# A change to a kernel

A Trainium2 kernel in Tile for eight cores. Each change is traced through the code before it is run; then its result is given, and at the end why.

## The inputs

From the reference program:

~~~python
D_MODEL = 1024
BATCH = 1
SEQ = 256
DEPTH = 1
DEC_BATCH = 1
DEC_SEQ = 2048
PAST_LEN = 128
D_MIX = D_MODEL
HEAD_DIM = 64
N_Q_HEADS = (D_MIX // 2) // HEAD_DIM
N_KV_HEADS = 2
Q_PER_KV = N_Q_HEADS // N_KV_HEADS
D_ATTN = N_Q_HEADS * HEAD_DIM
D_KV = N_KV_HEADS * HEAD_DIM
D_LRU = D_MIX - D_ATTN
N_LRU_BLOCKS = 8
LRU_BLOCK = D_LRU // N_LRU_BLOCKS
LRU_C = 8.0
CONV_W = 4
CONV_PAD = (2, 1)
D_IN = D_ATTN + 2 * D_KV + 2 * D_LRU
D_FF = 4 * D_MODEL
GRID_W = 64
ROPE_HALF = HEAD_DIM // 2
ROPE_THETA = 10000.0
Q_BLOCK = 128
EPS = 1e-6
kernel_name = "hymba_rglru_axial_gqa_encoder"
_drawn_inputs = setup_float32
def setup_float32(seed: int = 0) -> dict:
    key = jax.random.key(0)
    ks = jax.random.split(key, 20)
    f32 = jnp.float32
    def nrm(k, shape, scale):
        return jax.random.normal(k, shape, f32) * scale
    a0 = jax.random.uniform(ks[12], (DEPTH, 2, D_LRU), f32, minval=0.9, maxval=0.999)
    return {
        "x_prompt": nrm(ks[0], (BATCH, SEQ, D_MODEL), 1.0),
        "x_sample": nrm(ks[1], (DEC_BATCH, DEC_SEQ, D_MODEL), 1.0),
        "norm_mix_g": 1.0 + nrm(ks[2], (DEPTH, D_MODEL), 0.02),
        "w_in": nrm(ks[3], (DEPTH, D_MODEL, D_IN), D_MODEL ** -0.5),
        "q_norm_g": 1.0 + nrm(ks[4], (DEPTH, HEAD_DIM), 0.02),
        "k_norm_g": 1.0 + nrm(ks[5], (DEPTH, HEAD_DIM), 0.02),
        "conv_w": nrm(ks[6], (DEPTH, CONV_W, D_LRU), CONV_W ** -0.5),
        "conv_b": nrm(ks[7], (DEPTH, D_LRU), 0.01),
        "lru_wa": nrm(ks[8], (DEPTH, 2, N_LRU_BLOCKS, LRU_BLOCK, LRU_BLOCK), LRU_BLOCK ** -0.5),
        "lru_ba": nrm(ks[9], (DEPTH, 2, D_LRU), 0.01),
        "lru_wx": nrm(ks[10], (DEPTH, 2, N_LRU_BLOCKS, LRU_BLOCK, LRU_BLOCK), LRU_BLOCK ** -0.5),
        "lru_bx": nrm(ks[11], (DEPTH, 2, D_LRU), 0.01),
        "lru_lambda": jnp.log(a0) - jnp.log1p(-a0),
        "w_out": nrm(ks[13], (DEPTH, D_MIX, D_MODEL), D_MIX ** -0.5),
        "norm_mlp_g": 1.0 + nrm(ks[14], (DEPTH, D_MODEL), 0.02),
        "w_up": nrm(ks[15], (DEPTH, D_MODEL, D_FF), D_MODEL ** -0.5),
        "w_down": nrm(ks[16], (DEPTH, D_FF, D_MODEL), D_FF ** -0.5),
        "norm_final_g": 1.0 + nrm(ks[17], (D_MODEL,), 0.02),
    }
def setup_float32(seed=0):
    import zlib
    import numpy as np
    out = dict(_drawn_inputs(seed))
    spreads = {}
    factors = {'norm_mix_g': 4.647,
     'q_norm_g': 8.0,
     'k_norm_g': 8.0,
     'lru_ba': 36.691,
     'lru_bx': 33.948,
     'norm_mlp_g': 10.885,
     'norm_final_g': 8.213,
     'conv_b': 6.241}
    for name, (base, spread) in spreads.items():
        noise = np.random.default_rng([zlib.crc32(name.encode()), seed]).standard_normal(out[name].shape)
        drawn = base * np.exp(spread * noise) if base else spread * noise
        out[name] = __import__('jax').numpy.asarray(drawn.astype(out[name].dtype))
    for name, factor in factors.items():
        out[name] = (out[name] * factor).astype(out[name].dtype)
    return out
def setup_inputs():
    return {k: jnp.asarray(v).astype(jnp.bfloat16) for k, v in setup_float32(0).items()}
~~~

## The kernel

This version passes the check below.

~~~python
import numpy as np
import ml_dtypes
import concourse.bass as bass
import concourse.tile as tile
from concourse import mybir
from concourse.libnrt import PhysicalAddress, logical_to_physical_core_id, get_dma_mask_from_physical
BF = mybir.dt.bfloat16
F32 = mybir.dt.float32
ALU = mybir.AluOpType
AF = mybir.ActivationFunctionType
X = mybir.AxisListType.X
ALL8 = ("core_a", "core_b", "hbm")
GROUPS = [list(range(8))]
EPS = 1e-6
GC0 = 0.7978845608028654
GC1 = 0.044715
def input_shard_spec():
    return {
        "x_prompt": (None, ALL8, None),
        "x_sample": (None, ALL8, None),
        "conv_w": (None, None, ALL8),
        "conv_b": (None, ALL8),
        "lru_wa": (None, None, ALL8, None, None),
        "lru_wx": (None, None, ALL8, None, None),
        "lru_ba": (None, None, ALL8),
        "lru_bx": (None, None, ALL8),
        "lru_lambda": (None, None, ALL8),
    }
def _rope_tables():
    inv = (10000.0 ** (-np.arange(0, 32, 2, dtype=np.float32) / 32)).astype(np.float32)
    cos = np.zeros((8, 128, 3, 64), np.float32)
    sin = np.zeros((8, 128, 3, 64), np.float32)
    for core in range(8):
        for a in range(3):
            t = np.arange(128)
            pos = core * 256 + a * 128 + t if a < 2 else core * 32 + t % 32
            ar = (pos // 64).astype(np.float32)[:, None] * inv
            ac = (pos % 64).astype(np.float32)[:, None] * inv
            cos[core, :, a] = np.concatenate([np.cos(ar), np.cos(ar), np.cos(ac), np.cos(ac)], 1)
            sin[core, :, a] = np.concatenate([-np.sin(ar), np.sin(ar), -np.sin(ac), np.sin(ac)], 1)
    return np.concatenate([cos.reshape(8, 128, 192), sin.reshape(8, 128, 192)], 2)
def kernel(tc, ins, outs):
    nc = tc.nc
    bf = ml_dtypes.bfloat16
    rope_d = nc.inline_tensor(_rope_tables(), name="rope_tab")
    eye_d = nc.inline_tensor(np.eye(128, dtype=np.float32).astype(bf), name="eye_tab")
    cm = (np.arange(128)[:, None] % 32 == np.arange(128)[None, :] % 32).astype(np.float32)
    msk_d = nc.inline_tensor(cm.astype(bf), name="msk_tab")
    w_in = ins["w_in"][0]
    w_out = ins["w_out"][0]
    w_up = ins["w_up"][0]
    w_dn = ins["w_down"][0]
    xs_d = ins["x_sample"][0]
    xp_d = ins["x_prompt"][0]
    MP = tc.sbuf_pool(name="mem", bufs=1)
    M = MP.__enter__()
    p_sp = tc.psum_pool(name="p_sp", bufs=3, reuse_waits="tile")
    PSP = p_sp.__enter__()
    p_mm = tc.psum_pool(name="p_mm", bufs=1, reuse_waits="tile")
    PMM = p_mm.__enter__()
    def sp_t(dt=F32, n=1024):
        return PSP.tile([128, n], dt, name="sp", tag="sp")
    def mm_t(dt=F32, n=512):
        return PMM.tile([128, n], dt, name="mm", tag="mm")
    def acc_t():
        return PMM.tile([128, 512], F32, name="acc", tag="acc")
    K = 1024
    class Region:
        def __init__(self, lo, hi):
            self.lo, self.hi, self.cur = lo, hi, lo
        def __call__(self, name, shape, dt):
            nb = int(np.prod(shape[1:])) * (2 if dt == BF else 4)
            nb = (nb + 31) // 32 * 32
            o = self.cur
            self.cur += nb
            assert self.cur <= self.hi, (name, self.cur, self.hi)
            return M.tile(shape, dt, name=name, offset=o)
    W1 = Region(0, 64 * K)
    W2 = Region(64 * K, 80 * K)
    W3 = Region(80 * K, 144 * K)
    R = Region(144 * K, 207 * K)
    TOP = R
    xs = [R("xs%d" % a, [128, 1024], BF) for a in range(2)]
    ident = R("ident", [128, 128], BF)
    cmod = R("cmod", [128, 128], F32)
    misc = W1("misc", [128, 128], BF)
    small = R("small", [128, 64], F32)
    st = R("st", [128, 32], F32)
    mhalf = R("mhalf", [128, 32], F32)
    xq = R("xq", [128, 256], BF)
    xq4 = R("xq4", [128, 4, 256], BF)
    catA = [R("catA%d" % a, [128, 4, 128], BF) for a in range(2)]
    catP = R("catP", [128, 4, 32], BF)
    catR = R("catR", [128, 4, 288], BF)
    mpad = R("mpad", [128, 4], BF)
    x1a = R("x1a", [128, 1024], F32)
    x1q = R("x1q", [128, 256], F32)
    h2a = R("h2a", [128, 1024], BF)
    h2q = R("h2q", [128, 256], BF)
    h2TA = R("h2TA", [128, 8, 160], BF)
    h2TB = R("h2TB", [128, 8, 128], BF)
    gml = R("gml", [128, 1024], BF)
    gmq = R("gmq", [128, 256], BF)
    aTA = R("aTA", [128, 32, 160], BF)
    late0 = R.cur
    ks = W1("ks", [64, 2, 288], BF)
    vs = W1("vs", [128, 260], BF)
    vps = W1("vps", [128, 130], BF)
    kg = R("kg", [128, 8, 2, 288], BF)
    vg = R("vg", [128, 8, 260], BF)
    vpg = R("vpg", [128, 2, 130], BF)
    qT = [R("qT%d" % a, [128, 8, 128], BF) for a in range(2)]
    qTp = R("qTp", [64, 2, 128], BF)
    pts = [R("pt%d" % i, [128, 2, 2, 256], BF) for i in range(3)]
    late_end = R.cur
    orow = [R("orow%d" % i, [128, 2, 2, 64], BF) for i in range(2)]
    mxs = [R("mx%d" % i, [128, 32], F32) for i in range(4)]
    late1 = R.cur
    win_q = W1("win_q", [128, 8, 512], BF)
    win_y = W1("win_y", [128, 8, 512], BF)
    win_kv = W1("win_kv", [128, 8, 256], BF)
    win_xb = [W1("win_xb%d" % i, [128, 4, 512], BF) for i in range(2)]
    xpr = W1("xpr", [128, 1024], BF)
    rope = W1("rope", [128, 2, 3, 64], F32)
    cosg = W1("cosg", [128, 2, 2, 3, 64], F32)
    gqk = W1("gqk", [128, 2, 64], BF)
    gqf = W1("gqf", [128, 2, 64], F32)
    gmix = W1("gmix", [128, 8], BF)
    gmixf = W1("gmixf", [128, 8], F32)
    hT = [W1("hT%d" % a, [128, 8, n], BF) for a, n in enumerate((128, 128, 32))]
    yf = W1("yf", [128, 4, 288], F32)
    yu = W1("yu", [128, 4, 288], F32)
    rbc = W1("rbc", [128, 288], F32)
    junk = W1("junk", [128, 1024], BF)
    diag = W1("diag", [128, 3, 128], F32)
    onesf = W1("onesf", [128, 128], F32)
    qtmp = [[W2("qt%d%d" % (i, j), [128, 512], F32) for j in range(4)] for i in range(2)]
    ktmp = [W3("kt%d" % j, [128, 384], F32) for j in range(4)]
    krow = W3("krow", [128, 3, 128], BF)
    xbs = W3("xbs", [128, 4, 288], BF)
    gy = W3("gy", [128, 4, 288], BF)
    recr = W3("recr", [128, 4, 288], BF)
    xpd = W3("xpd", [128, 2308], BF)
    xcb = W3("xcb", [128, 2304], BF)
    thr = W3("thr", [128, 2304], F32)
    thi = W3("thi", [128, 2304], F32)
    ev = W3("ev", [128, 2304], F32)
    hbt = W3("hbt", [128, 2304], BF)
    hs = W3("hs", [64, 2304], BF)
    vec = W3("vec", [128, 8], BF)
    vecf = W3("vecf", [128, 8], F32)
    sp_ = W3("sp_", [128, 16], F32)
    wraw = W3("wraw", [128, 2, 64], BF)
    wab = W3("wab", [128, 128], BF)
    wxb = W3("wxb", [128, 128], BF)
    dcw = W3("dcw", [128, 2, 64], BF)
    esum = W3("esum", [128, 2, 64], BF)
    win_r = w_in.rearrange("(k p) n -> p k n", p=128)
    DVE, ACT, POOL, PE = mybir.EngineType.DVE, mybir.EngineType.Activation, mybir.EngineType.Pool, mybir.EngineType.PE
    gate = mybir.DependencyInfo(mybir.DependencyClass.Sync, mybir.DependencyReason.DATA)
    def gated(d, on):
        tc.add_manual_dep(d.ins, on.ins.name, gate, reason="keep the exchanges' DMA rings free")
    ms_ = tc.manual_schedule(engines={POOL, PE, ACT, DVE})
    ms_.__enter__()
    nc.sync.dma_start(out=xs[0][:], in_=xs_d[0:128])
    nc.scalar.dma_start(out=ident[:], in_=eye_d[:, :])
    nc.sync.dma_start(out=xs[1][:], in_=xs_d[128:256])
    nc.scalar.dma_start(out=gmix[:], in_=ins["norm_mix_g"][0].rearrange("(k p) -> p k", p=128))
    nc.sync.dma_start(out=xpr[0:32, :], in_=xp_d)
    nc.scalar.dma_start(out=gqk[:, 1, :], in_=ins["k_norm_g"][0].partition_broadcast(128))
    nc.sync.dma_start(out=win_kv[:], in_=win_r[:, :, 512:768])
    for i in range(2):
        nc.sync.dma_start(out=win_xb[i][:], in_=win_r[:, 4 * i:4 * i + 4, 768:1280])
    nc.gpsimd.dma_start(out=rope[:].rearrange("p a b c -> p (a b c)"), in_=rope_d[bass.ds(nc.gpsimd.partition_id(), 1), :, :].rearrange("o p f -> (o p) f"))
    nc.gpsimd.dma_start(out=gqk[:, 0, :], in_=ins["q_norm_g"][0].partition_broadcast(128))
    for j, nm in ((2, "lru_lambda"), (0, "lru_ba"), (1, "lru_bx")):
        nc.gpsimd.dma_start(out=vec[:, j:j + 1], in_=ins[nm][0].flatten().rearrange("(c o) -> c o", o=1))
    nc.gpsimd.dma_start(out=vec[0:64, 3:4], in_=ins["conv_b"][0].rearrange("(c o) -> c o", o=1))
    nc.gpsimd.dma_start(out=vec[:, 4:6], in_=ins["conv_w"][0].flatten().rearrange("(w x) -> x w", x=128))
    nc.gpsimd.dma_start(out=wraw[:, 0, :], in_=ins["lru_wa"][0].rearrange("d o c e -> (d o c) e"))
    nc.gpsimd.dma_start(out=wraw[:, 1, :], in_=ins["lru_wx"][0].rearrange("d o c e -> (d o c) e"))
    nc.gpsimd.dma_start(out=misc[:], in_=msk_d[:, :])
    nc.vector.memset(mhalf[:], -0.5)
    nc.vector.memset(small[:], 0.0)
    nc.vector.memset(st[:], 0.0)
    nc.scalar.activation(small[:, 63:64], mhalf[:, 0:1], AF.Exp)
    nc.vector.memset(onesf[:], 1.0)
    for a in range(2):
        nc.vector.memset(qT[a][64:128], 0.0)
    nc.vector.memset(vs[:], 1.0)
    nc.vector.memset(vps[:], 1.0)
    nc.vector.memset(wab[:], 0.0)
    nc.vector.memset(wxb[:], 0.0)
    nc.vector.memset(esum[:], 0.0)
    nc.vector.memset(xpd[:, 0:2], 0.0)
    nc.vector.memset(xpd[:, 2048:2052], 0.0)
    nc.vector.memset(xpd[:, 2306:2308], 0.0)
    nc.vector.memset(sp_[:, 7:8], 0.25)
    TN = (128, 128, 32)
    XS = (xs[0][:], xs[1][:], xpr[0:32, :])
    evx = []
    for a in range(3):
        n = TN[a]
        tp = (sp_t if a else mm_t)(BF, 1024)
        for k in range(8):
            nc.tensor.transpose(tp[:, n * k:n * k + n], XS[a][:, 128 * k:128 * k + 128], ident[0:n, 0:n])
        nc.scalar.activation(junk[0:n, :], XS[a], AF.Square, accum_out=st[0:n, 16 + a:17 + a])
        evx.append(nc.vector.tensor_tensor(hT[a][:], tp[:, 0:8 * n].rearrange("p (k q) -> p k q", k=8), gmix[:].unsqueeze(2).to_broadcast([128, 8, n]), op=ALU.mult))
    for i in range(2):
        gated(nc.sync.dma_start(out=win_q[:, 4 * i:4 * i + 4, :], in_=win_r[:, 4 * i:4 * i + 4, 0:512]), evx[i])
    gated(nc.sync.dma_start(out=win_y[:], in_=win_r[:, :, 1280:1792]), evx[2])
    for j in range(1, 4):
        nc.vector.tensor_copy(st[32 * j:32 * j + 32, 18:19], st[0:32, 18:19])
    nc.vector.tensor_scalar(st[:, 0:3], st[:, 16:19], 1.0 / 1024, EPS, op0=ALU.mult, op1=ALU.add)
    nc.vector.tensor_scalar(st[:, 4:7], st[:, 0:3], EPS, None, op0=ALU.mult)
    nc.gpsimd.tensor_tensor(st[:, 12:15], st[:, 0:3], mhalf[:, 0:3], op=ALU.pow)
    for a in range(3):
        nc.vector.tensor_scalar(diag[:, a, :], ident[:], st[:, 12 + a:13 + a], None, op0=ALU.mult)
    def rope_tab(eng, qk):
        if qk == 0:
            eng.tensor_scalar(gqf[:, 0, :], gqk[:, 0, :], 0.125, None, op0=ALU.mult)
        else:
            eng.tensor_copy(gqf[:, 1, :], gqk[:, 1, :])
        eng.tensor_tensor(cosg[:, qk, 0], rope[:, 0], gqf[:, qk, :].unsqueeze(1).to_broadcast([128, 3, 64]), op=ALU.mult)
        gsw = gqf[:, qk, :].rearrange("p (h s e) -> p h s e", h=2, s=2)
        o = cosg[:, qk, 1].rearrange("p a (h s e) -> p a h s e", h=2, s=2)
        i_ = rope[:, 1].rearrange("p a (h s e) -> p a h s e", h=2, s=2)
        for s in range(2):
            eng.tensor_tensor(o[:, :, :, s], i_[:, :, :, s], gsw[:, :, 1 - s].unsqueeze(1).to_broadcast([128, 3, 2, 16]), op=ALU.mult)
    rope_tab(nc.vector, 1)
    rope_tab(nc.gpsimd, 0)
    nc.gpsimd.memset(kg[64:128].bitcast(F32), float(np.array([0x3F803F80], np.uint32).view(np.float32)[0]))
    nc.scalar.activation(sp_[:, 0:1], vec[:, 2:3], AF.Abs)
    nc.scalar.activation(sp_[:, 1:2], sp_[:, 0:1], AF.Exp, scale=-1.0)
    nc.scalar.activation(sp_[:, 2:3], sp_[:, 1:2], AF.Ln, bias=1.0)
    nc.scalar.activation(sp_[:, 15:16], sp_[:, 2:3], AF.Exp)
    def rope_math_parts(eng, src, A, H, ti, a0, t1, t2):
        f = A * H * 64
        v4 = lambda t: t[:, 0:f].rearrange("p (a h e) -> p a h e", a=A, h=H)
        cs = cosg[:, ti, 0, a0:a0 + A].unsqueeze(2).to_broadcast([128, A, H, 64])
        sn = cosg[:, ti, 1, a0:a0 + A]
        for hh in range(2):
            for s in range(2):
                b = 32 * hh + 16 * s
                eng.tensor_tensor(v4(t2)[:, :, :, b:b + 16], src[:, :, :, b + 16 - 32 * s:b + 32 - 32 * s],
                                  sn[:, :, b:b + 16].unsqueeze(2).to_broadcast([128, A, H, 16]), op=ALU.mult)
        yield 0
        eng.tensor_tensor(v4(t1), src, cs, op=ALU.mult)
        yield 1
        eng.tensor_tensor(t1[:, 0:f], t1[:, 0:f], t2[:, 0:f], op=ALU.add)
    def rope_math(*a):
        for _ in rope_math_parts(*a):
            pass
    def rope_ss(src, A, H, a0, sq, sscol):
        AH = A * H
        f = AH * 64
        ss = small[:, sscol:sscol + AH]
        nc.scalar.activation(sq[:, 0:f].rearrange("p (a h e) -> p a h e", a=A, h=H) if A > 1 else sq[:, 0:f], src if A > 1 else src.rearrange("p a h e -> p (a h e)"), AF.Square)
        nc.vector.tensor_reduce(ss, sq[:, 0:f].rearrange("p (h e) -> p h e", e=64), axis=X, op=ALU.add)
        e3 = st[:, 4 + a0:4 + a0 + A].unsqueeze(2).to_broadcast([128, A, H])
        s3 = ss.rearrange("p (a h) -> p a h", a=A)
        nc.vector.scalar_tensor_tensor(s3, s3, 1.0 / 64, e3, op0=ALU.mult, op1=ALU.add)
        nc.gpsimd.tensor_tensor(ss, ss, mhalf[:, 0:AH], op=ALU.pow)
        return ss
    def rope_fin(t1, ss, AH, dst):
        nc.vector.tensor_tensor(dst, t1[:, 0:64 * AH].rearrange("p (h e) -> p h e", e=64), ss.unsqueeze(2).to_broadcast([128, AH, 64]), op=ALU.mult)
    def rope_pool(src, H, a0, tmp, sscol, dst):
        raw, sq, t1, t2 = tmp
        f = H * 64
        ss = small[:, sscol:sscol + H]
        nc.scalar.activation(raw[:, 0:f], src, AF.Copy)
        if H > 2:
            nc.gpsimd.tensor_tensor(sq[:, 0:f], raw[:, 0:f], raw[:, 0:f], op=ALU.mult)
            nc.vector.tensor_reduce(ss, sq[:, 0:f].rearrange("p (h e) -> p h e", e=64), axis=X, op=ALU.add)
        else:
            for h in range(H):
                nc.scalar.activation(sq[:, 64 * h:64 * h + 64], src[:, 64 * h:64 * h + 64], AF.Square, accum_out=small[:, sscol + h:sscol + h + 1])
        nc.gpsimd.tensor_scalar(ss, ss, 1.0 / 64, st[:, 4 + a0:5 + a0], op0=ALU.mult, op1=ALU.add)
        nc.gpsimd.tensor_tensor(ss, ss, mhalf[:, 0:H], op=ALU.pow)
        rope_math(nc.gpsimd, raw[:, 0:f].rearrange("p (a h e) -> p a h e", a=1, h=H), 1, H, 0, a0, t1, t2)
        nc.gpsimd.tensor_tensor(dst, t1[:, 0:f].rearrange("p (h e) -> p h e", e=64), ss.unsqueeze(2).to_broadcast([128, H, 64]), op=ALU.mult)
    pkv = sp_t()
    for a in range(2):
        for k in range(8):
            nc.tensor.matmul(pkv[:, 256 * a:256 * a + 256], hT[a][:, k, :], win_kv[:, k, :], start=(k == 0), stop=(k == 7))
    for k in range(8):
        for j in range(4):
            nc.tensor.matmul(pkv[32 * j:32 * j + 32, 512:768], hT[2][:, k, :], win_kv[:, k, :], start=(k == 0), stop=(k == 7))
    pk3 = pkv[:, 0:768].rearrange("p (a f) -> p a f", f=256)
    pk = pk3[:, :, 0:128].rearrange("p a (h e) -> p a h e", h=2)
    ssk = rope_ss(pk, 3, 2, 0, ktmp[1], 0)
    rope_math(nc.vector, pk, 3, 2, 1, 0, ktmp[2], ktmp[3])
    rope_fin(ktmp[2], ssk, 6, krow[:].rearrange("p a (h e) -> p (a h) e", e=64))
    wq = win_q[:].rearrange("p k (g c d) -> p k c g d", g=2, c=4)
    qrows = [W3("qrow%d" % a, [128, 512], BF) for a in range(3)]
    def q_mm(p, a, k):
        nc.tensor.matmul(p[:], hT[a][:, k, :], wq[:, k], start=(k == 0), stop=(k == 7))
    def q_transpose(a):
        H = 8 if a < 2 else 2
        tq = sp_t(BF, 1024) if a == 0 else mm_t(BF, 1024)
        for g in range(2):
            for c in range(H // 2):
                o = 128 * (g * (H // 2) + c)
                nc.tensor.transpose(tq[0:64, o:o + 128], qrows[a][:, 128 * c + 64 * g:128 * c + 64 * g + 64], ident[:])
        dst = qT[a][0:64].rearrange("p h t -> p (h t)") if a < 2 else qTp[:].rearrange("p g t -> p (g t)")
        (nc.scalar.copy if a == 1 else nc.vector.tensor_copy)(dst, tq[0:64, 0:128 * H])
    def ch_mm(p, w, q):
        for a, o in enumerate((0, 128, 256)):
            for k in range(8):
                nc.tensor.matmul(p[:, o:o + TN[a]], w(k)[:, q:512:4], hT[a][:, k, :], start=(k == 0), stop=(k == 7))
    q3 = lambda t, H: t.rearrange("p (h e) -> p h e", e=64)
    bp = mm_t()
    for a, (o, n) in enumerate(((0, 128), (128, 128), (256, 32))):
        nc.tensor.matmul(bp[:, o:o + n], onesf[0:n, :], diag[0:n, a, 0:n], start=True, stop=True)
    nc.scalar.activation(rbc[:], bp[:, 0:288], AF.Copy)
    def x_br(q):
        p = sp_t(F32, 512) if q % 2 else acc_t()
        ch_mm(p, lambda k: win_xb[k // 4][:, k % 4, :], q)
        nc.vector.tensor_tensor(xbs[:, q, :], p[:, 0:288], rbc[:], op=ALU.mult)
    x_br(0)
    x_br(1)
    pq0 = sp_t(F32, 512)
    for k in range(3):
        q_mm(pq0, 0, k)
    tk = mm_t(BF, 576)
    for g in range(2):
        for a, n in ((0, 128), (1, 128), (2, 32)):
            nc.tensor.transpose(tk[0:64, 288 * g + 128 * a:288 * g + 128 * a + n], krow[0:n, a, 64 * g:64 * g + 64], ident[0:n, 0:n])
    nc.vector.tensor_copy(ks[:].rearrange("p g t -> p (g t)"), tk[0:64, :])
    with tc.collective(replica_groups=GROUPS, shared_outs=[kg[0:64]], sems=1, stream="kv") as cc:
        (r,) = cc.sems
        i = cc.remote_dma_broadcast_einops(kg[0:64].rearrange("p r g t -> p r (g t)"), ks[:].rearrange("p g t -> p (g t)"), remote_sem=r, repeat="R p f -> S p R f")
        cc.wait_inc(r, i, acquire=[kg[0:64]])
    nc.vector.tensor_tensor(vs[:].rearrange("p (a g e) -> p a g e", a=2, g=2)[:, :, :, 0:64],
                            pk3[:, 0:2, 128:256].rearrange("p a (g e) -> p a g e", g=2),
                            st[:, 12:14].unsqueeze(2).unsqueeze(3).to_broadcast([128, 2, 2, 64]), op=ALU.mult)
    nc.vector.tensor_scalar(vps[:].rearrange("p (g e) -> p g e", g=2)[:, :, 0:64], pk3[:, 2, 128:256].rearrange("p (g e) -> p g e", g=2), st[:, 14:15], None, op0=ALU.mult)
    nc.vector.tensor_copy(vecf[:, 0:3], vec[:, 0:3])
    nc.vector.tensor_copy(vecf[:, 4:6], vec[:, 4:6])
    nc.vector.tensor_copy(vecf[0:64, 3:4], vec[0:64, 3:4])
    nc.vector.tensor_copy(vecf[64:128, 3:4], vec[0:64, 3:4])
    nc.vector.tensor_scalar(sp_[:, 3:4], vecf[:, 2:3], -1.0, 0.0, op0=ALU.mult, op1=ALU.max)
    nc.vector.tensor_tensor(sp_[:, 4:5], sp_[:, 2:3], sp_[:, 3:4], op=ALU.add)
    nc.vector.tensor_scalar(sp_[:, 5:6], sp_[:, 4:5], -4.0, None, op0=ALU.mult)
    nc.vector.tensor_scalar(sp_[:, 6:7], sp_[:, 4:5], -8.0, None, op0=ALU.mult)
    nc.vector.tensor_scalar(sp_[:, 8:10], vecf[:, 0:2], 0.5, None, op0=ALU.mult)
    for k in range(3, 8):
        q_mm(pq0, 0, k)
    ssq = rope_ss(pq0[:].rearrange("p (a h e) -> p a h e", a=1, h=8), 1, 8, 0, qtmp[0][1], 8)
    for f in rope_math_parts(nc.vector, pq0[:].rearrange("p (a h e) -> p a h e", a=1, h=8), 1, 8, 0, 0, qtmp[0][2], qtmp[0][3]):
        x_br(2 + f)
    with tc.collective(replica_groups=GROUPS, shared_outs=[xpd[:]], sems=1, stream="lru") as cc:
        (r,) = cc.sems
        i = 0
        for h in range(2):
            sl = slice(64 * h, 64 * h + 64)
            i += cc.remote_dma_broadcast_einops(xpd[sl, 2 - h:2050 - h], xbs[:, :, 0:256], remote_sem=r, rearrange="R (S p) q f -> S (p q) (R f)")
            i += cc.remote_dma_broadcast_einops(xpd[sl, 2052 - h:2308 - h], xbs[:, :, 256:288], remote_sem=r, rearrange="R (S p) q f -> S (p q) (R f)")
        cc.wait_inc(r, i, acquire=[xpd[:]])
    rope_fin(qtmp[0][2], ssq, 8, q3(qrows[0][:], 8))
    for h in range(2):
        sl = slice(64 * h, 64 * h + 64)
        nc.vector.tensor_copy(esum[sl, h, :], ident[sl, sl])
        for w2 in range(2):
            nc.vector.tensor_scalar(dcw[sl, w2, :], ident[sl, sl], vecf[sl, 4 + w2:5 + w2], None, op0=ALU.mult)
    for h in range(2):
        sl = slice(64 * h, 64 * h + 64)
        nc.vector.tensor_copy(wab[sl, sl], wraw[sl, 0, :])
        nc.vector.tensor_copy(wxb[sl, sl], wraw[sl, 1, :])
    nc.gpsimd.tensor_copy(cmod[:], misc[:])
    with tc.collective(replica_groups=GROUPS, shared_outs=[vg[:], vpg[:]], sems=1, stream="v") as cc:
        (r,) = cc.sems
        i = cc.remote_dma_broadcast_einops(vg[:], vs[:], remote_sem=r, repeat="R p f -> S p R f")
        i += cc.remote_dma_broadcast_einops(vpg[:], vps[0:32], remote_sem=r, repeat="R (p q) f -> S (R p) q f", sizes={"q": 2})
        cc.wait_inc(r, i, acquire=[vg[:], vpg[:]])
    CH = [(0, 512), (512, 512), (1024, 512), (1536, 512), (2048, 256)]
    def rev(t, base, L_, s0, n, off=0):
        hi = base + L_ - 1 - s0 + off
        lo = hi - n
        return t[:, hi:(lo if lo >= 0 else None):-1]
    lru_ev = []
    def lru_conv(ci):
        o, n = CH[ci]
        T_, s0, pb = (2048, o, 0) if ci < 4 else (256, 0, 2050)
        p = acc_t() if ci % 2 else mm_t()
        for w2 in range(2):
            nc.tensor.matmul(p[0:64, 0:n], dcw[:, w2, :], xpd[:, pb + s0 + 2 * w2:pb + s0 + 2 * w2 + n], start=(w2 == 0), stop=(w2 == 1))
            nc.tensor.matmul(p[64:128, 0:n], dcw[:, w2, :], rev(xpd, pb, T_, s0, n, 2 * w2), start=(w2 == 0), stop=(w2 == 1))
        if ci < 2:
            lru_ev.append(nc.vector.tensor_scalar(xcb[:, o:o + n], p[:, 0:n], vecf[:, 3:4], None, op0=ALU.add))
        else:
            lru_ev.append(nc.scalar.activation(xcb[:, o:o + n], p[:, 0:n], AF.Identity, bias=vecf[:, 3:4]))
    def lru_gates(ci):
        o, n = CH[ci]
        p = sp_t()
        for gi, wt in enumerate((wab, wxb)):
            nc.tensor.matmul(p[:, 512 * gi:512 * gi + n], wt[:], xcb[:, o:o + n], start=True, stop=True)
        for gi, dst in ((1, thi), (0, thr)):
            nc.scalar.activation(dst[:, o:o + n], p[:, 512 * gi:512 * gi + n], AF.Tanh, bias=sp_[:, 8 + gi:9 + gi], scale=0.5)
        nc.vector.scalar_tensor_tensor(thi[:, o:o + n], thi[:, o:o + n], 1.0, xcb[:, o:o + n], op0=ALU.add, op1=ALU.mult)
        nc.scalar.activation(thr[:, o:o + n], thr[:, o:o + n], AF.Exp, bias=sp_[:, 5:6], scale=sp_[:, 5:6])
        nc.gpsimd.tensor_tensor(ev[:, o:o + n], thr[:, o:o + n], thr[:, o:o + n], op=ALU.mult)
    def lru_root():
        nc.scalar.activation(ev[:], ev[:], AF.Sqrt, bias=sp_[:, 7:8], scale=-0.25)
    def lru_mul():
        for o, n in CH:
            nc.gpsimd.tensor_tensor(ev[:, o:o + n], ev[:, o:o + n], thi[:, o:o + n], op=ALU.mult)
    def lru_scan(ci):
        o, n = CH[ci]
        nc.vector.tensor_tensor_scan(out=ev[:, o:o + n], data0=thr[:, o:o + n], data1=ev[:, o:o + n], initial=ev[:, o - 1:o] if 0 < ci < 4 else 0.0, op0=ALU.mult, op1=ALU.add)
        nc.gpsimd.tensor_copy(hbt[:, o:o + n], ev[:, o:o + n])
    def lru_sum(ci):
        o, n = CH[ci]
        base, T_, s0 = (0, 2048, o) if ci < 4 else (2048, 256, 0)
        p = mm_t()
        nc.tensor.matmul(p[0:64, 0:n], esum[:, 0, :], hbt[:, o:o + n], start=True, stop=False)
        nc.tensor.matmul(p[0:64, 0:n], esum[:, 1, :], rev(hbt, base, T_, s0, n), start=False, stop=True)
        nc.scalar.activation(hs[:, o:o + n], p[0:64, 0:n], AF.Copy, scale=0.5)
    def lru_return():
        with tc.collective(replica_groups=GROUPS, shared_outs=[recr[:]], sems=1, stream="lru") as cc:
            (r,) = cc.sems
            i = cc.remote_dma_broadcast_einops(recr[:, :, 0:256], hs[:, 0:2048], remote_sem=r, rearrange="R (p q) (S f) -> S (R p) q f", sizes={"q": 4, "S": 8})
            i += cc.remote_dma_broadcast_einops(recr[:, :, 256:288], hs[:, 2048:2304], remote_sem=r, rearrange="R (p q) (S f) -> S (R p) q f", sizes={"q": 4, "S": 8})
            cc.wait_inc(r, i, acquire=[recr[:]])
    def cat_r():
        nc.gpsimd.tensor_tensor(catR[:].rearrange("p q t -> p (q t)"), recr[:].rearrange("p q t -> p (q t)"), gy[:].rearrange("p q t -> p (q t)"), op=ALU.mult)
    yf2, yu2 = (t[:].rearrange("p q t -> p (q t)") for t in (yf, yu))
    def y_mm(q, p):
        ch_mm(p, lambda k: win_y[:, k, :], q)
        nc.vector.tensor_tensor(yf[:, q, :], p[:, 0:288], rbc[:], op=ALU.mult)
    def y_poly():
        nc.scalar.activation(yu2, yf2, AF.Square)
        nc.gpsimd.tensor_scalar(yu2, yu2, GC0 * GC1, GC0, op0=ALU.mult, op1=ALU.add)
        nc.gpsimd.tensor_tensor(yu2, yu2, yf2, op=ALU.mult)
    def y_tanh():
        nc.scalar.activation(yu2, yu2, AF.Tanh)
        nc.vector.scalar_tensor_tensor(gy[:].rearrange("p q t -> p (q t)"), yu2, 1.0, yf2, op0=ALU.add, op1=ALU.mult)
    units = [(a, cp) for a in range(2) for cp in range(2)]
    def smax_piece(i):
        u, idx = i // 8, i % 8
        if u > 3:
            return
        a, cp = units[u]
        c, kq = idx // 4, idx % 4
        p = sp_t()
        for g in range(2):
            nc.tensor.matmul(p[:, 512 * g:512 * g + 512], qT[a][:, 4 * g + 2 * cp + c, :], kg[:, 2 * kq:2 * kq + 2, g, 0:256], start=True, stop=True)
        nc.vector.tensor_reduce(mxs[u][:, 0:16].rearrange("p (g c k) -> p g c k", g=2, c=2)[:, :, c, kq:kq + 1].rearrange("p g o -> p (g o)"),
                                p[:].rearrange("p (g f) -> p g f", g=2), axis=X, op=ALU.max)
    def aug_dve(u):
        mx = mxs[u]
        nc.vector.tensor_reduce(mx[:, 16:20], mx[:, 0:16].rearrange("p (g k) -> p g k", k=4), axis=X, op=ALU.max)
        nc.vector.tensor_scalar(mpad[:], mx[:, 16:20], -1.0, None, op0=ALU.mult)
    def aug_pe(u):
        a, cp = units[u]
        tm = mm_t()
        for i in range(4):
            nc.tensor.matmul(tm[64:65, 128 * i:128 * i + 128], mpad[:, i:i + 1], ident[:], start=True, stop=True)
        nc.scalar.copy(qT[a][64:65].rearrange("p (g c) t -> p g c t", g=2)[:, :, 2 * cp:2 * cp + 2, :],
                              tm[64:65, :].rearrange("p (g c t) -> p g c t", g=2, c=2))
    def st_exp(u, kk):
        a, cp = units[u]
        sp = sp_t()
        for k2 in range(2):
            for g in range(2):
                nc.tensor.matmul(sp[:, 512 * g + 256 * k2:512 * g + 256 * k2 + 256], kg[:, kk, g, 128 * k2:128 * k2 + 128], qT[a][:, 4 * g + 2 * cp:4 * g + 2 * cp + 2, :], start=True, stop=True)
        pt = pts[(8 * u + kk) % 3]
        nc.scalar.activation(pt[:].rearrange("p g k f -> p (g k f)"), sp[:], AF.Exp)
        return pt
    def pv(u, kk, pt, acc):
        for k2 in range(2):
            for g in range(2):
                for c in range(2):
                    i = 2 * g + c
                    nc.tensor.matmul(acc[:, 65 * i:65 * i + 65], pt[:, g, k2, 128 * c:128 * c + 128], vg[:, kk, 130 * k2 + 65 * g:130 * k2 + 65 * g + 65],
                                     start=(kk == 0 and k2 == 0 and i == 0), stop=(kk == 7 and k2 == 1 and i == 3))
    def unit_norm(u, acc):
        ob = orow[u % 2]
        v = acc[:, 0:260].rearrange("p (g c e) -> p g c e", g=2, c=2)
        rc = small[:, 32 + 4 * (u % 2):36 + 4 * (u % 2)].rearrange("p (g c) -> p g c", g=2)
        nc.vector.reciprocal(rc.unsqueeze(3), v[:, :, :, 64:65])
        for g in range(2):
            nc.vector.tensor_tensor(ob[:, :, g, :], v[:, g, :, 0:64], rc[:, g, :].unsqueeze(2).to_broadcast([128, 2, 64]), op=ALU.mult)
    def unit_out(u):
        a, cp = units[u]
        ob = orow[u % 2]
        t = mm_t(BF, 256)
        for c in range(2):
            nc.tensor.transpose(t[:, 128 * c:128 * c + 128], ob[:, c].rearrange("p g e -> p (g e)"), ident[:])
        nc.scalar.copy(catA[a][:, 2 * cp:2 * cp + 2, :], t[:].rearrange("p (c q) -> p c q", c=2))
    W2b = W1
    obp = W2b("orowp", [128, 2, 64], BF)
    pns = [W2b("pn%d" % g, [128, 256], BF) for g in range(2)]
    ptps = [W2b("ptp%d" % g, [128, 256], BF) for g in range(2)]
    def pa_s(g):
        p = sp_t(F32, 512)
        nc.tensor.matmul(p[:, 0:256], qTp[:, g, :], kg[0:64, :, g, 256:288], start=True, stop=True)
        mx = small[:, 44 + 2 * g:46 + 2 * g]
        nc.vector.reduce_max(mx[:, 0:1], p[:, 0:256], axis=X)
        nc.vector.tensor_scalar(mx[:, 1:2], mx[:, 0:1], -1.0, None, op0=ALU.mult)
        nc.scalar.activation(pns[g][:], p[:, 0:256], AF.Exp, bias=mx[:, 1:2])
    def pa_t(g):
        t = mm_t(BF, 256)
        for q in range(2):
            nc.tensor.transpose(t[:, 128 * q:128 * q + 128], pns[g][:, q:256:2], ident[:])
        nc.vector.tensor_copy(ptps[g][:], t[:])
    def pa_v():
        p = sp_t(F32, 512)
        for g in range(2):
            for q in range(2):
                nc.tensor.matmul(p[:, 65 * g:65 * g + 65], ptps[g][:, 128 * q:128 * q + 128], vpg[:, q, 65 * g:65 * g + 65], start=(q == 0), stop=(q == 1))
        v = p[:, 0:130].rearrange("p (i e) -> p i e", e=65)
        rc = small[:, 40:42]
        nc.vector.reciprocal(rc.unsqueeze(2), v[:, :, 64:65])
        nc.vector.tensor_tensor(obp[:], v[:, :, 0:64], rc.unsqueeze(2).to_broadcast([128, 2, 64]), op=ALU.mult)
    def pa_o():
        t = mm_t(BF, 128)
        nc.tensor.transpose(t[:], obp[:].rearrange("p g e -> p (g e)"), ident[:])
        nc.vector.tensor_copy(catP[:], t[:].rearrange("p (c t) -> p c t", c=4))
    mcount = [0]
    def smax_next(n=1):
        for _ in range(n):
            smax_piece(mcount[0])
            mcount[0] += 1
    pq1 = acc_t()
    for k in range(4):
        q_mm(pq1, 1, k)
    q_transpose(0)
    for k in range(4, 8):
        q_mm(pq1, 1, k)
    smax_next()
    rope_pool(pq1[:], 8, 1, qtmp[1], 16, q3(qrows[1][:], 8))
    y_mm(0, sp_t(F32, 512))
    lru_conv(0)
    smax_next()
    lru_gates(0)
    lru_conv(1)
    smax_next()
    lru_conv(2)
    lru_gates(1)
    smax_next(2)
    lru_conv(3)
    y_mm(1, mm_t())
    lru_gates(2)
    smax_next()
    lru_conv(4)
    smax_next()
    lru_gates(3)
    y_mm(2, acc_t())
    smax_next()
    aug_dve(0)
    lru_gates(4)
    y_mm(3, mm_t())
    smax_next(2)
    lru_root()
    smax_next()
    aug_pe(0)
    smax_next(3)
    lru_mul()
    def qp_():
        p = sp_t(F32, 512)
        for k in range(8):
            for j in range(4):
                nc.tensor.matmul(p[32 * j:32 * j + 32, 0:128], hT[2][:, k, :], wq[:, k, j], start=(k == 0), stop=(k == 7))
        rope_pool(p[:, 0:128], 2, 2, qtmp[0], 24, q3(qrows[2][:, 0:128], 2))
    F = {}
    def put(u, kk, f, *a):
        F.setdefault((u, kk), []).append((f, a))
    def at(i, f, *a):
        put(i // 8, i % 8, f, *a)
    at(2, q_transpose, 1)
    for ci, i in enumerate((5, 6, 7, 8, 9)):
        at(i, lru_scan, ci)
    at(9, qp_)
    for ci, i in enumerate((10, 11, 12, 13, 15)):
        at(i, lru_sum, ci)
    at(10, y_poly)
    at(12, lambda: late_loads())
    at(15, lru_return)
    at(16, y_tanh)
    at(17, q_transpose, 2)
    at(18, pa_s, 0)
    at(19, pa_s, 1)
    at(21, pa_t, 0)
    at(21, cat_r)
    at(22, pa_t, 1)
    at(23, pa_v)
    at(24, pa_o)
    at(24, lambda: w_out_half(0, 0, 0))
    at(24, lambda: w_out_half(0, 0, 1))
    at(25, lambda: w_out_half(0, 1, 0))
    at(25, lambda: w_out_half(0, 1, 1))
    at(28, lambda: w_out_prompt())
    at(29, lambda: w_out_prompt_n())
    at(30, lambda: w_out_tr(0))
    at(31, lambda: w_out_prompt_tr())
    on = lru_ev[0]
    def late_loads():
        woutA = M.tile([128, 4, 1024], BF, name="woutA", offset=64 * K)
        woutL = M.tile([128, 4, 1024], BF, name="woutL", offset=72 * K)
        gated(nc.sync.dma_start(out=woutA[:].rearrange("(g d) c n -> g d c n", g=2)[0], in_=w_out[0:256].rearrange("(c d) n -> d c n", d=64)), on)
        gated(nc.sync.dma_start(out=woutA[:].rearrange("(g d) c n -> g d c n", g=2)[1], in_=w_out[256:512].rearrange("(c d) n -> d c n", d=64)), on)
        gated(nc.sync.dma_start(out=woutL[:], in_=w_out[512:1024].rearrange("(x q) n -> x q n", q=4)), on)
        gated(nc.sync.dma_start(out=gml[:], in_=ins["norm_mlp_g"][0].partition_broadcast(128)), on)
        for j in range(4):
            gated(nc.sync.dma_start(out=gmq[32 * j:32 * j + 32, :], in_=ins["norm_mlp_g"][0][256 * j:256 * j + 256].partition_broadcast(32)), on)
            gated(nc.sync.dma_start(out=xq[32 * j:32 * j + 32, :], in_=xp_d[:, 256 * j:256 * j + 256]), on)
            gated(nc.sync.dma_start(out=xq4[32 * j:32 * j + 32], in_=xs_d[128:256].rearrange("(s t) d -> t s d", s=4)[:, :, 256 * j:256 * j + 256]), on)
        wout.extend((woutA, woutL))
    def late_wup():
        wup_r = w_up.rearrange("(k p) n -> p k n", p=128)
        wup = []
        for f in range(16):
            t = M.tile([128, 8, 256], BF, name="wup%d" % f, offset=4 * K * f)
            gated(nc.sync.dma_start(out=t[:], in_=wup_r[:, :, 256 * f:256 * f + 256]), on)
            wup.append(t)
        return wup
    wout = []
    def wo(k, h0, n):
        return wout[k // 4][:, k % 4, h0:h0 + n]
    def rnorm(xt, nfree, g, out, col, combine, jk_):
        s = small[:, col:col + 1]
        if jk_ is not None:
            nc.scalar.activation(jk_, xt, AF.Square, accum_out=s)
        if combine:
            p = mm_t()
            nc.tensor.matmul(p[:, 0:1], cmod[:], s, start=True, stop=True)
            s = p[:, 0:1]
        nc.vector.tensor_scalar(small[:, col + 1:col + 2], s, 1.0 / 1024, EPS, op0=ALU.mult, op1=ALU.add)
        nc.gpsimd.tensor_tensor(small[:, col + 1:col + 2], small[:, col + 1:col + 2], mhalf[:, 0:1], op=ALU.pow)
        nc.vector.scalar_tensor_tensor(out, xt, small[:, col + 1:col + 2], g, op0=ALU.mult, op1=ALU.mult)
    x1 = [x1a, None]
    h2 = [h2a, None]
    hold = {}
    def w_out_half(a, h, part):
        if part == 0:
            hold[0] = mm_t()
        p = hold[0]
        for k in range(4 * part, 4 * part + 4):
            lh = catA[a][:, k, :] if k < 4 else catR[:, k - 4, 128 * a:128 * a + 128]
            nc.tensor.matmul(p[:], lh, wo(k, 512 * h, 512), start=(k == 0), stop=(k == 7))
        if part:
            hs_ = slice(512 * h, 512 * h + 512)
            nc.vector.tensor_tensor(x1[a][:, hs_], p[:], xs[a][:, hs_], op=ALU.add)
            if h:
                rnorm(x1[a][:], 1024, gml[:], h2[a][:], 48 + 2 * a, False, h2[a][:])
    def w_out_tr(a):
        t = mm_t(BF, 1024)
        for k in range(8):
            nc.tensor.transpose(t[:, 128 * k:128 * k + 128], h2[a][:, 128 * k:128 * k + 128], ident[:])
        dst = (h2TA if a == 0 else h2TB)[:, :, 0:128]
        for i in range(2):
            eng = nc.vector.tensor_copy if i else nc.scalar.copy
            eng(dst[:, 4 * i:4 * i + 4, :], t[:, 512 * i:512 * i + 512].rearrange("p (k q) -> p k q", k=4))
    def w_out_prompt():
        p = mm_t()
        for k in range(8):
            lh = catP[:, k, :] if k < 4 else catR[:, k - 4, 256:288]
            for j in range(4):
                nc.tensor.matmul(p[32 * j:32 * j + 32, 0:256], lh, wo(k, 256 * j, 256), start=(k == 0), stop=(k == 7))
        nc.vector.tensor_tensor(x1q[:], p[:, 0:256], xq[:], op=ALU.add)
        nc.scalar.activation(h2q[:], x1q[:], AF.Square, accum_out=small[:, 52:53])
    def w_out_prompt_n():
        rnorm(x1q[:], 256, gmq[:], h2q[:], 52, True, None)
    def w_out_prompt_tr():
        t = mm_t(BF, 256)
        for b in range(2):
            nc.tensor.transpose(t[:, 128 * b:128 * b + 128], h2q[:, 128 * b:128 * b + 128], ident[:])
        nc.vector.tensor_copy(h2TA[:, :, 128:160].rearrange("p (j b) t -> p b j t", b=2), t[:].rearrange("p (b j t) -> p b j t", b=2, j=4))
    steps = [(u, kk) for u in range(4) for kk in range(8)]
    ptq, accs = [], {}
    NS = {0: 1, 1: 1, 3: 1, 4: 1, 10: 1, 11: 1, 12: 2, 13: 2, 14: 1, 15: 1, 16: 1, 17: 1, 18: 1, 19: 1, 20: 2}
    def pv_step(i):
        u, kk = steps[i]
        if kk == 0:
            accs[u] = acc_t()
        pv(u, kk, ptq[i], accs[u])
        if kk == 1 and u:
            unit_out(u - 1)
        if kk == 7:
            unit_norm(u, accs[u])
    for i, (u, kk) in enumerate(steps):
        ptq.append(st_exp(u, kk))
        smax_next(NS.get(i, 0))
        if i >= 2:
            pv_step(i - 2)
        if i in (5, 13, 21):
            aug_dve(u + 1)
        if i in (6, 14, 22):
            aug_pe(u + 1)
        for f, a_ in F.get((u, kk), ()):
            f(*a_)
    pv_step(30)
    pv_step(31)
    ms_.__exit__(None, None, None)
    wup = late_wup()
    wdn_r = w_dn.rearrange("(k p) n -> p k n", p=128)
    wdn = []
    for f in range(16):
        t = M.tile([128, 2, 1024], BF, name="wdn%d" % f, offset=80 * K + 4 * K * f)
        gated(nc.sync.dma_start(out=t[:], in_=wdn_r[:, 2 * f:2 * f + 2, :]), on)
        wdn.append(t)
    RL = Region(late0, late_end)
    rl = [RL("rl%d" % i, [128, 640], F32) for i in range(2)]
    aTB = RL("aTB", [128, 32, 128], BF)
    x1s = RL("x1s", [128, 4, 256], F32)
    h2s = RL("h2s", [128, 4, 256], BF)
    gfl = RL("gfl", [128, 1024], BF)
    gfq = RL("gfq", [128, 256], BF)
    yq = RL("yq", [128, 256], BF)
    jk = RL("jk", [128, 1024], BF)
    nf = ins["norm_final_g"]
    nf = nf[:] if not isinstance(nf, bass.AP) else nf
    gated(nc.sync.dma_start(out=gfl[:], in_=nf.partition_broadcast(128)), on)
    for j in range(4):
        gated(nc.sync.dma_start(out=gfq[32 * j:32 * j + 32, :], in_=nf[256 * j:256 * j + 256].partition_broadcast(32)), on)
    unit_out(3)
    p = sp_t()
    for s_ in range(4):
        for k in range(8):
            lh = catA[1][:, k, 32 * s_:32 * s_ + 32] if k < 4 else catR[:, k - 4, 128 + 32 * s_:160 + 32 * s_]
            for j in range(4):
                nc.tensor.matmul(p[32 * j:32 * j + 32, 256 * s_:256 * s_ + 256], lh, wo(k, 256 * j, 256), start=(k == 0), stop=(k == 7))
    nc.vector.tensor_tensor(x1s[:].rearrange("p s d -> p (s d)"), p[:], xq4[:].rearrange("p s d -> p (s d)"), op=ALU.add)
    for s_ in range(4):
        nc.scalar.activation(jk[:, 0:256], x1s[:, s_], AF.Square, accum_out=small[:, 48 + s_:49 + s_])
    p = mm_t()
    nc.tensor.matmul(p[:, 0:4], cmod[:], small[:, 48:52], start=True, stop=True)
    nc.vector.tensor_scalar(st[:, 20:24], p[:, 0:4], 1.0 / 1024, EPS, op0=ALU.mult, op1=ALU.add)
    nc.gpsimd.tensor_tensor(st[:, 20:24], st[:, 20:24], mhalf[:, 0:4], op=ALU.pow)
    for s_ in range(4):
        nc.vector.scalar_tensor_tensor(h2s[:, s_], x1s[:, s_], st[:, 20 + s_:21 + s_], gmq[:], op0=ALU.mult, op1=ALU.mult)
    t = mm_t(BF, 1024)
    for s_ in range(4):
        for b in range(2):
            o = 256 * s_ + 128 * b
            nc.tensor.transpose(t[:, o:o + 128], h2s[:, s_, 128 * b:128 * b + 128], ident[:])
    for s_ in range(4):
        nc.vector.tensor_copy(h2TB[:, :, 32 * s_:32 * s_ + 32].rearrange("p (j b) t -> p b j t", b=2), t[:, 256 * s_:256 * s_ + 256].rearrange("p (b j t) -> p b j t", b=2, j=4))
    def up_block(f0, nf_, w, h2T, aT, i):
        p = sp_t()
        per = nf_ // 2
        for b in range(2):
            for j in range(per):
                f = f0 + b * per + j
                for k in range(8):
                    nc.tensor.matmul(p[:, 512 * b + w * j:512 * b + w * j + w], wup[f // 2][:, k, 128 * (f % 2):128 * (f % 2) + 128], h2T[:, k, :], start=(k == 0), stop=(k == 7))
        for b in range(2):
            r_ = rl[b]
            n = per * w
            nc.scalar.activation(r_[:, 0:n], p[:, 512 * b:512 * b + n], AF.Relu)
            nc.vector.tensor_tensor(aT[:, f0 + b * per:f0 + b * per + per, :].rearrange("p f t -> p (f t)"), r_[:, 0:n], r_[:, 0:n], op=ALU.mult)
    for i in range(8):
        up_block(4 * i, 4, 160, h2TA, aTA, i)
    for i in range(4):
        up_block(8 * i, 8, 128, h2TB, aTB, i)
    def dn(k, h0, n):
        return wdn[k // 2][:, k % 2, h0:h0 + n]
    yg = M.tile([128, 8, 1024], BF, name="yg", offset=0)
    ygs = [M.tile([128, 8, 256], BF, name="yg%d" % i, offset=16 * K + 4 * K * i) for i in range(5)]
    for t in ygs + [yg]:
        nc.gpsimd.memset(t[:], 0.0)
    def gather0(dst, src, stream):
        with tc.collective(replica_groups=GROUPS, shared_outs=[dst[:]], sems=1, stream=stream) as cc:
            (r,) = cc.sems
            for arm in tc.SwitchCoreId([mybir.EngineType.Pool], n=512):
                me = arm.logical % 8
                phys = logical_to_physical_core_id(arm.logical - me, arm.node_id_4)
                to = PhysicalAddress.from_phys(phys, node_id=arm.node_id_4)
                n = 0
                for o in range(8):
                    fr = PhysicalAddress.from_phys(logical_to_physical_core_id(arm.logical - me + o, arm.node_id_4), node_id=arm.node_id_4)
                    mk = 0xFFFF if fr.phys == to.phys else get_dma_mask_from_physical(fr.phys, to.phys)
                    n += bin(mk).count("1")
                    if o == me:
                        mask = mk
                cc.remote_dma(dst[:, me, :], src, remote_sem=r, pid=to.pnc, routing_id=to.rid, dma_engine_mask=mask)
                if me == 0:
                    cc.wait_inc(r, n, acquire=[dst[:]])
    ys = h2s
    def down_packed(x1_, aT_, y_, g_, col, dst, stream, out_view, last=False):
        p = sp_t(F32, 512)
        for k in range(32):
            for j in range(4):
                nc.tensor.matmul(p[32 * j:32 * j + 32, 0:256], aT_(k), dn(k, 256 * j, 256), start=(k == 0), stop=(k == 31))
        nc.vector.tensor_tensor(x1_, x1_, p[:, 0:256], op=ALU.add)
        rnorm(x1_, 256, gfq[:], y_, col, True, jk[:, 0:256])
        gather0(dst, y_, stream)
        for j in range(4):
            (nc.scalar if j % 2 and last else nc.sync).dma_start(out=out_view[:, :, 256 * j:256 * j + 256], in_=dst[32 * j:32 * j + 32, :, :])
    down_packed(x1q[:], lambda k: aTA[:, k, 128:160], yq[:], gfq, 54, ygs[4], "o0", outs[0][0].rearrange("(R t) d -> t R d", t=32))
    p = sp_t()
    for h in range(2):
        for k in range(32):
            nc.tensor.matmul(p[:, 512 * h:512 * h + 512], aTA[:, k, 0:128], dn(k, 512 * h, 512), start=(k == 0), stop=(k == 31))
        nc.vector.tensor_tensor(x1a[:, 512 * h:512 * h + 512], x1a[:, 512 * h:512 * h + 512], p[:, 512 * h:512 * h + 512], op=ALU.add)
    rnorm(x1a[:], 1024, gfl[:], h2a[:], 56, False, jk[:])
    gather0(yg, h2a[:], "o1")
    orow_ = outs[1][0].rearrange("(R x) d -> x R d", x=256)
    nc.sync.dma_start(out=orow_[0:128], in_=yg[:])
    for s_ in range(4):
        down_packed(x1s[:, s_], lambda k: aTB[:, k, 32 * s_:32 * s_ + 32], ys[:, s_], gfq, 58, ygs[s_], "s%d" % s_, orow_[128 + 32 * s_:160 + 32 * s_], s_ == 3)
    p_mm.__exit__(None, None, None)
    p_sp.__exit__(None, None, None)
    MP.__exit__(None, None, None)
~~~

## The check

Each version is built for the chip and then run in the instruction-level simulator with its race detector on. The run must end, and the outputs must be finite and agree with the reference within bounds. A version can fail by a data race, a semaphore race, a deadlock, NaN or inf, wrong values, a read of memory that it has not written, or a refusal by the build. The simulator fills memory that was never written with NaN and refuses most reads of bytes that still belong to an earlier tile. Tile gives a tile its slot at its first write; tiles of one tag take their slots in the order in which the code first writes them, while other ready work may be reordered; a deadlock over slots is found when the kernel is built.

## Change 1, to the kernel above

~~~diff
--- before.py
+++ after.py
@@ -264,21 +264,25 @@
         return ss
     def rope_fin(t1, ss, AH, dst):
         nc.vector.tensor_tensor(dst, t1[:, 0:64 * AH].rearrange("p (h e) -> p h e", e=64), ss.unsqueeze(2).to_broadcast([128, AH, 64]), op=ALU.mult)
-    def rope_pool(src, H, a0, tmp, sscol, dst):
+    def rope_pool_parts(src, H, a0, tmp, sscol, dst):
         raw, sq, t1, t2 = tmp
         f = H * 64
         ss = small[:, sscol:sscol + H]
         nc.scalar.activation(raw[:, 0:f], src, AF.Copy)
         if H > 2:
-            nc.gpsimd.tensor_tensor(sq[:, 0:f], raw[:, 0:f], raw[:, 0:f], op=ALU.mult)
+            nc.scalar.activation(sq[:, 0:f], src, AF.Square)
             nc.vector.tensor_reduce(ss, sq[:, 0:f].rearrange("p (h e) -> p h e", e=64), axis=X, op=ALU.add)
         else:
             for h in range(H):
                 nc.scalar.activation(sq[:, 64 * h:64 * h + 64], src[:, 64 * h:64 * h + 64], AF.Square, accum_out=small[:, sscol + h:sscol + h + 1])
         nc.gpsimd.tensor_scalar(ss, ss, 1.0 / 64, st[:, 4 + a0:5 + a0], op0=ALU.mult, op1=ALU.add)
         nc.gpsimd.tensor_tensor(ss, ss, mhalf[:, 0:H], op=ALU.pow)
-        rope_math(nc.gpsimd, raw[:, 0:f].rearrange("p (a h e) -> p a h e", a=1, h=H), 1, H, 0, a0, t1, t2)
+        yield
+        yield from rope_math_parts(nc.gpsimd, raw[:, 0:f].rearrange("p (a h e) -> p a h e", a=1, h=H), 1, H, 0, a0, t1, t2)
         nc.gpsimd.tensor_tensor(dst, t1[:, 0:f].rearrange("p (h e) -> p h e", e=64), ss.unsqueeze(2).to_broadcast([128, H, 64]), op=ALU.mult)
+    def rope_pool(*a):
+        for _ in rope_pool_parts(*a):
+            pass
     pkv = sp_t()
     for a in range(2):
         for k in range(8):
@@ -386,10 +390,7 @@
         for w2 in range(2):
             nc.tensor.matmul(p[0:64, 0:n], dcw[:, w2, :], xpd[:, pb + s0 + 2 * w2:pb + s0 + 2 * w2 + n], start=(w2 == 0), stop=(w2 == 1))
             nc.tensor.matmul(p[64:128, 0:n], dcw[:, w2, :], rev(xpd, pb, T_, s0, n, 2 * w2), start=(w2 == 0), stop=(w2 == 1))
-        if ci < 2:
-            lru_ev.append(nc.vector.tensor_scalar(xcb[:, o:o + n], p[:, 0:n], vecf[:, 3:4], None, op0=ALU.add))
-        else:
-            lru_ev.append(nc.scalar.activation(xcb[:, o:o + n], p[:, 0:n], AF.Identity, bias=vecf[:, 3:4]))
+        lru_ev.append(nc.scalar.activation(xcb[:, o:o + n], p[:, 0:n], AF.Identity, bias=vecf[:, 3:4]))
     def lru_gates(ci):
         o, n = CH[ci]
         p = sp_t()
@@ -434,7 +435,8 @@
         nc.gpsimd.tensor_tensor(yu2, yu2, yf2, op=ALU.mult)
     def y_tanh():
         nc.scalar.activation(yu2, yu2, AF.Tanh)
-        nc.vector.scalar_tensor_tensor(gy[:].rearrange("p q t -> p (q t)"), yu2, 1.0, yf2, op0=ALU.add, op1=ALU.mult)
+        nc.gpsimd.tensor_scalar(yu2, yu2, 1.0, None, op0=ALU.add)
+        nc.gpsimd.tensor_tensor(gy[:].rearrange("p q t -> p (q t)"), yu2, yf2, op=ALU.mult)
     units = [(a, cp) for a in range(2) for cp in range(2)]
     def smax_piece(i):
         u, idx = i // 8, i % 8
@@ -528,34 +530,38 @@
     q_transpose(0)
     for k in range(4, 8):
         q_mm(pq1, 1, k)
-    smax_next()
-    rope_pool(pq1[:], 8, 1, qtmp[1], 16, q3(qrows[1][:], 8))
-    y_mm(0, sp_t(F32, 512))
     lru_conv(0)
     smax_next()
+    rp = rope_pool_parts(pq1[:], 8, 1, qtmp[1], 16, q3(qrows[1][:], 8))
+    next(rp)
     lru_gates(0)
+    next(rp)
     lru_conv(1)
     smax_next()
     lru_conv(2)
     lru_gates(1)
-    smax_next(2)
+    next(rp)
+    smax_next()
     lru_conv(3)
-    y_mm(1, mm_t())
     lru_gates(2)
     smax_next()
+    y_mm(0, mm_t())
+    lru_gates(3)
+    for _ in rp:
+        pass
     lru_conv(4)
     smax_next()
-    lru_gates(3)
+    y_mm(1, mm_t())
+    lru_gates(4)
+    smax_next()
+    lru_root()
     y_mm(2, acc_t())
-    smax_next()
+    smax_next(2)
     aug_dve(0)
-    lru_gates(4)
     y_mm(3, mm_t())
-    smax_next(2)
-    lru_root()
     smax_next()
     aug_pe(0)
-    smax_next(3)
+    smax_next(4)
     lru_mul()
     def qp_():
         p = sp_t(F32, 512)
@@ -574,7 +580,7 @@
     at(9, qp_)
     for ci, i in enumerate((10, 11, 12, 13, 15)):
         at(i, lru_sum, ci)
-    at(10, y_poly)
+    at(9, y_poly)
     at(12, lambda: late_loads())
     at(15, lru_return)
     at(16, y_tanh)
~~~

### Trace

**Step 1. The hunks in order.**
- `rope_pool` becomes a generator, `rope_pool_parts`. For H = 8 the squares go from Pool (`raw` times `raw`) to ACT (`AF.Square` of the PSUM `src`). It has a bare `yield` and the two yields of `rope_math_parts`. Buffers are `qtmp[1]`, `small[:, 16:24]`, `qrows[1]` and PSUM `pq1` (tag `acc`).
- `lru_conv`: chunks 0 and 1 leave PSUM by ACT, no longer by DVE.
- `y_tanh`: one DVE instruction becomes two on Pool, over `yu`, `yf` and `gy`.
- The prologue between `pq1` and `lru_mul` is reordered. Tags `acc` (1 slot), `mm` (1 slot) and `sp` (3 slots) are taken in a new order, and the `smax_next` counts change.
- `y_poly` goes from step 10 to step 9.

**Step 2. The generator.** Do all its parts run, and in order? The first `next(rp)` runs the ACT copy, the ACT Square, the DVE reduce and the two Pool operations on `ss`, then stops at `yield`. The second runs the four Pool products into `t2` and stops at `yield 0`. The third writes `t1` and stops at `yield 1`. The `for _ in rp` runs the add and the write of `dst`. `rope_pool` drains the generator for `qp_`, where H = 2. `qrows[1]` is therefore complete before `at(2, q_transpose, 1)`. ACT may read PSUM and write SBUF, so `AF.Square` of `src` is legal, and `sq` is fp32.

**Step 3. `acc` and `mm`, one slot each.** Engine order is program order under `manual_schedule`; can a slot wait be circular?
- `acc`: `pq1` is last read by the ACT copy and Square in the first `next(rp)`. `lru_conv(1)` takes the slot after that, `lru_conv(3)` follows conv 1's ACT read, and `y_mm(2, acc_t())` follows conv 3's. The next is `accs[0]`, after the DVE read in `y_mm(2)`.
- `mm`: `tk` is read by the `ks` copy; then come conv 0 (ACT), conv 2 (ACT), `y_mm(0)` (DVE), conv 4 (ACT), `y_mm(1)` (DVE), `y_mm(3)` (DVE) and `tm` in `aug_pe(0)` (ACT).

Each reader is written before the next taker, and what the reader needs is written earlier still. No cycle follows.

**Step 4. `sp` and the ACT order.** ACT does conv 0, then the copy and Square, then gates 0. Gates 3 follows conv 3, and gates 4 follows conv 4. `lru_root` reads the whole of `ev`, so all five Pool squares must come first; the fifth is in `lru_gates(4)`, the line group before it. Those squares need only ACT's Exp results, already earlier on ACT. The `sp` tiles of gates are freed by Tanh and those of smax by DVE reduces. Nothing in front of these waits on `lru_root`.

**Step 5. `lru_conv` on ACT.** `bias=vecf[:, 3:4]` is written by two DVE copies before the collective "v". `lru_ev[0]` still exists as an instruction for `gated(..., on)`. This closes.

**Step 6. `y_tanh` and `y_poly`.** `yu2`, `yf2` and `gy` are all in SBUF, so Pool may touch them; the Trainium skill's PSUM page bars it only from PSUM. The add of 1.0 in place and then the product by `yf2` equals the old formula. `y_poly` at step 9 reads all four `yf[:, q, :]`, written in the prologue. `cat_r` at step 21 follows `y_tanh` at 16. This is sound.

**Step 7. How many smax pieces run, and are they still enough?** Each `smax_piece(i)` fills, for u = i // 8, two columns of `mxs[u]`, namely 4c + kq and 8 + 4c + kq. `aug_dve(u)` reads all of `mx[:, 0:16]`, so it needs all eight pieces of u first.

Old prologue: 1, 1, 1, 2, 1, 1, 1 makes 8 before `aug_dve(0)`; then 2, 1, 3 makes 14.

New prologue: after conv 0 one (1), after conv 1 one (2), after the third `next(rp)` one (3), after gates 2 one (4), after conv 4 one (5), after gates 4 one (6), after `y_mm(2)` two (8). `aug_dve(0)` is satisfied with exactly 8. After `y_mm(3)` one (9), after `aug_pe(0)` four (13).

The new total is 13 against 14. Does some later consumer depend on the lost piece? `NS` was not altered.

**Step 8. The main loop with 13.** In a trip, `smax_next(NS.get(i, 0))` runs before `if i in (5, 13, 21): aug_dve(u + 1)`.
- i = 0, 1, 3, 4 give 14, 15, 16, 17. At i = 5 `aug_dve(1)` needs pieces 8 to 15, so 16 are enough.
- i = 10 gives 18, 11 gives 19, 12 (two) gives 21, 13 (two) gives 23. Then `aug_dve(2)` runs in the same trip, i = 13, u + 1 = 2. It needs pieces 16 to 23, that is 24 issued. Only 0 to 22 have been.
- The old count at that point is 24 exactly.

Piece 23 has u = 2, idx = 7, c = 1, kq = 3, so columns 7 and 15 of `mxs[2]` are missing. It is issued at i = 14, after the read.

**Step 9. Does anything else write these two columns?** `mxs` are four separate tiles, `R("mx%d" % i, [128, 32], F32)`, placed after `late_end`. No memset names them. The writers are the reduce in `smax_piece` and, in `aug_dve`, `mx[:, 16:20]`. The `RL` overlay spans `late0` to `late_end` and comes later. Columns 7 and 15 are therefore unwritten when `nc.vector.tensor_reduce(mx[:, 16:20], mx[:, 0:16]...)` reads them. DVE order is fixed, so every schedule meets it.

**Step 10. The last unit.** i = 14 gives 24, 15 to 19 give 29, 20 (two) gives 31. At i = 21 `aug_dve(3)` needs 32; piece 31 is never issued at all, and `mxs[3]` columns 7 and 15 stay unwritten for the whole run. The same fault occurs a second time.

**Step 11. What the value would do.** The memory holds NaN there. If the maximum passes it on, `mpad`, then row 64 of `qT[1]`, then the scores and `pt` become NaN. If the maximum dropped NaN, the shift would come from fewer keys and the softmax would mostly survive. The Trainium skill does not say how the maximum treats NaN. The read itself of bytes never written comes before either.

**Step 12. Weighing.** The slot orders, the generator, the ACT and Pool moves and the earlier `y_poly` all close. One fault is certain on every schedule: the prologue issues 13 pieces in place of 14, and `aug_dve(2)` at i = 13 reads columns 7 and 15 of `mxs[2]` before piece 23 writes them. The forecast is a read of never-written memory, with NaN on the way as the nearest alternative name for the same fault.

Verdict before the run: it reads memory that it has not written, or goes out of bounds (chance of passing: 4 in 100).

### Result

The version read memory that it had not written, or went out of bounds.

~~~text
concourse.bass_interp.WorkerFailure: Worker process crashed during simulation: 2 (exit code 1), 3 (exit code 1)
Worker 2 raised RuntimeError: Attempt to read data for sbuf tensor mx2_143 (id: 46) accessed memory that's partially uninitialized
(The other workers' errors are in this exception's `raised`, and on stderr.)
~~~

## Trying a fix

Steps 7 to 10 found this fault. The message's `mx2_143` is `mxs[2]`: the prologue issues 13 smax pieces in place of 14, so `aug_dve(2)` at i = 13 reads columns 7 and 15 before piece 23. Piece 31 is lost likewise. The repair restores one prologue piece, after `aug_dve(0)`.

~~~diff
--- before.py
+++ after.py
@@ -562,5 +562,5 @@
     smax_next()
     aug_pe(0)
-    smax_next(4)
+    smax_next(5)
     lru_mul()
     def qp_():
~~~

The prologue total returns to 14, so with `NS` unchanged 24 pieces precede `aug_dve(2)` and 32 precede `aug_dve(3)`. Pieces 9 to 13 touch only `mxs[1]` and `qT[0]`, so they race with nothing in `aug_pe(0)`. Each takes an `sp` slot and frees it by a DVE reduce. The remaining risk is a second fault in the reordered prologue that the crash hid, such as a slot cycle or a value slip; the trace's steps 2 to 6 found none. Chance of passing: 88 in 100.

The patched version passed the check.

The patched version passed, which confirms that one more prologue piece supplies both `aug_dve(2)` and `aug_dve(3)`; it was not run on a chip. The patch cures the fault and gives up none of the change, though no hunk was tested alone. The forecast's "touch only `mxs[1]` and `qT[0]`" is false: those pieces also read `kg` and write `sp` tiles. They read other head columns of `qT[0]` than `aug_pe(0)` writes.

## Why change 1 failed

The rule comes from the code's own indexing: `aug_dve(u)` reads `mx[:, 0:16]`, so all eight `smax_piece` calls of unit u must be issued before it. Before the change the prologue and `NS` together met this with no piece to spare at trip 13.

A chip (not run) could be harmed too, depending on the stale values. The maximum would take whatever SBUF held in two columns and omit one pair of key blocks. A large stale value could drive the exponentials to zero, and too small a maximum could overflow them.

The trace in hindsight. The forecast before the run was right, and by the real cause. Steps 7 and 8 decided it and hold when recounted, as does the total of 31 in step 10.

Step 11 left open how a maximum treats NaN; the result makes that moot for this run, because the read itself is refused. The second occurrence in step 10, `mxs[3]` without piece 31, is not shown by the message. The patched version does not have it: its count reaches 32 at trip 20, before `aug_dve(3)` at trip 21. The count did not rest on left-out lines.

To carry over. When a reordering redistributes calls that advance a shared counter such as `smax_next`, total the calls up to each consumer, including later consumers fed by an unaltered table such as `NS`, and compare with the pieces each one reads.
